# Hybrid layer: gated FFN, linear attention beside sliding-window attention, second FFN

A Trainium2 kernel in raw Bass, and a series of changes to it. Each change is traced through the code, then its result is given.

The kernel runs a gated feed-forward block, then gated linear attention (GLA) and sliding-window attention (SWA) side by side, then an output projection and a second feed-forward block. Weight units stream through four `raw` slots; ACT and DVE split each into a high and a low part, and PE adds three products per k tile in PSUM. During the 19 input tiles the engines also walk a shared schedule of gaps `g`, in which GLA scores are built level by level (`level_scores`, `level_take`) and 16 SWA passes are pipelined. DVE evicts PSUM into `proj`, ACT applies table functions, and Pool takes part of the residual work. Each engine has one program, and counted semaphores such as `proj_evicted`, `lv_taken`, `gg_silu` and `norm_summed` order them.

## The inputs

The reference program's inputs, by name, type and shape:

~~~text
x: float32 [1, 512, 1024]
meta_tokens: float32 [16, 1024]
ffn1_pre_norm: float32 [1, 1024]
ffn1_w_gate: float32 [1, 1024, 2816]
ffn1_w_up: float32 [1, 1024, 2816]
ffn1_w_down: float32 [1, 2816, 1024]
ffn1_post_norm: float32 [1, 1024]
mix_pre_norm: float32 [1, 1024]
w_in: float32 [1, 1024, 2320]
gla_w_a2: float32 [1, 16, 256]
gla_b_a: float32 [1, 256]
gla_out_norm: float32 [1, 128]
swa_sinks: float32 [1, 8]
swa_out_norm: float32 [1, 512]
w_out: float32 [1, 1024, 1024]
mix_post_norm: float32 [1, 1024]
ffn2_pre_norm: float32 [1, 1024]
ffn2_w_gate: float32 [1, 1024, 2816]
ffn2_w_up: float32 [1, 1024, 2816]
ffn2_w_down: float32 [1, 2816, 1024]
ffn2_post_norm: float32 [1, 1024]
~~~

## The kernel

This version passes the check below. Parts that the changes do not touch are left out, as marked.

~~~python
from contextlib import ExitStack
import numpy as np
import concourse.bass as bass
from concourse import mybir
F32 = mybir.dt.float32
F32R = mybir.dt.float32r
U32 = mybir.dt.uint32
ALU = mybir.AluOpType
ACT = mybir.ActivationFunctionType
AX_X = mybir.AxisListType.X
P = 128
D_MODEL = 1024
SEQ = 512
N_META = 16
L = SEQ + N_META
D_FF = 2816
EPS = 1e-6
KD = D_MODEL // P
KF = D_FF // P
KH = KF // 2
GLA_HEADS, GLA_DK, GLA_DV, GATE_RANK = 4, 64, 128, 16
GLA_TAU = 16.0
SWA_HEADS, KV_HEADS, HEAD_DIM = 8, 2, 64
GROUP = SWA_HEADS // KV_HEADS
ROPE_THETA = 10000.0
NEG = -1e30
C = 128
NC = SEQ // C
SPAN = N_META + 2 * C
LEVELS = [64, 32, 16, 8, 4, 2, 1]
T_GA, T_GK, T_GQ, T_SV, T_SK, T_SQ, T_GV, T_GG = 0, 1, 3, 5, 6, 7, 11, 15
N_IN = 19
UP_UNITS, DOWN_UNITS = 2 * KF, 2 * KD
U_UP1 = 0
U_DOWN1 = U_UP1 + UP_UNITS
U_IN = U_DOWN1 + DOWN_UNITS
U_OUT = U_IN + N_IN
U_UP2 = U_OUT + KD
U_DOWN2 = U_UP2 + UP_UNITS
N_UNITS = U_DOWN2 + DOWN_UNITS
RAW, OPS = 4, 2
W_UP, W_DOWN = KD * P, KH * P
V_PRE1, V_POST1, V_PREM, V_POSTM, V_PRE2, V_POST2 = (KD * n for n in range(6))
V_SWA = 6 * KD
V_GLA = V_SWA + 4
V_BA = V_GLA + 1
V_SINK = V_BA + 2
V_EPS = V_SINK + SWA_HEADS
N_VEC = V_EPS + 2
N_PRE1, N_POST1, N_PREM, N_SWA, N_GLA, N_POSTM, N_PRE2, N_POST2 = 0, 1, 3, 4, 5, 6, 8, 9
BEFORE = {N_PRE1: 0, N_PREM: 1, N_PRE2: 3}
POST = {N_POST1: 0, N_POSTM: 1, N_POST2: 2}
HALVED = [1, 2, 1]
BLOCKS = 4
LEAD_LAG, SUM_STEP, SPREAD_STEP = (KD, KD - 2), 3, 5
POOL_TILES = (3, 6)
PAIR, PASSES = 2, NC * KV_HEADS * 2
def whole_tiles_before(post):
    return sum(KD - n for n in HALVED[:post])
def halves_before(post):
    return 2 * sum(HALVED[:post])
def norm_copies(norm):
    return norm + 1 - 2 * (norm > N_GLA)
def hybrid_layer(nc, x_t, vecs, up1, down1, w_in, w_a2, w_out, up2, down2, cos_t, sin_t, ident, select, band,
                 level_mask, out):
    ctx = ExitStack()
    with ctx:
        def sb(name, shape, dt, stack=ctx):
            return stack.enter_context(nc.sbuf_tensor(name, shape, dt))
        def sem(name):
            return ctx.enter_context(nc.semaphore(name))
# ... lines 72 to 137 left out
        ps = ctx.enter_context(nc.psum_tensor("ps", [P, 8, 512], F32))
# ... lines 139 to 171 left out
        out_dve, out_pool, stored = sem("out_dve"), sem("out_pool"), sem("stored")
        def f32(ap):
            return ap.bitcast(F32)
        def unit(base, j, i=0):
            return base + j + RAW * i, (base + j) % RAW, (base + j) // RAW + i, (base + j) % OPS
        def in_psum(bank, n_tok):
            return ps[:, bank:bank + 2, 0:L // 2] if n_tok == L else ps[:, bank, 0:SEQ]
        def row(ap, n_tok):
            return ap.rearrange("p (b n) -> p b n", b=2) if n_tok == L else ap[:, 0:SEQ]
        def tokens(n_tok):
            return slice(L - n_tok, L)
        def half_cols(half, n_tok):
            return slice(half * (n_tok // 2), (half + 1) * (n_tok // 2))
        def h_cols(half, n_tok):
            start = L - n_tok + half * (n_tok // 2)
            return slice(start, start + n_tok // 2)
        def pool_tiles_before(k):
            return sum(n < k for n in POOL_TILES)
        def in_bank(j):
            return 2 * j if j < 3 else 2 * ((j - 3) % 2)
# ... lines 192 to 198 left out
        gk, gq = proj[:, 0:2, :], proj[:, 2:4, N_META:L]
        gv, gg = proj[:, 4:8, :], proj[:, 12:16, N_META:L]
        sk, sv = kv2[:, 0, :], kv2[:, 1, :]
        sq_heads = proj[:, 8:12, N_META:L]
        o_gla = proj[:, 0:4, 0:SEQ]
        o_swa = sq_heads
        z_log_t = attn[:, 0:2 * L].rearrange("p (t n) -> p t n", t=2)
        z_min = k_out[:, :, :]
        state = k_out[:, :, 0:SEQ].rearrange("p t (c n) -> p t c n", c=NC)
        attn_heads = attn[:, :].rearrange("p (h n) -> p h n", h=GLA_HEADS)
        GAP_Z = 2 * 3 + 1
        GAP_B, GAP_DECAY, GAP_LV = GAP_Z + 2, GAP_Z + 3, 2 * 6 + 1
        GAP_TURN = GAP_LV + len(LEVELS) + 1
        GAP_SWA = GAP_TURN + 1
        assert GAP_SWA + PASSES == 2 * N_IN
        FREE = slice(3 * P, 4 * P)
        v_work = {}
        for n in range(4):
            for b in (0, 2):
# ... lines 218 to 223 left out
        def v_done(g):
            return sum(other < g for other in v_work)
        def swa_pass(p):
            return p // (NC * KV_HEADS), (p // KV_HEADS) % NC, p % KV_HEADS
        block = ctx.enter_context(nc.Block())
        @block.sync
        def _(sp):
            def load(src, base, j, width, i=0):
                u, slot, turn, _ = unit(base, j, i)
                if base + j >= RAW:
                    sp.wait_ge(lo_split, u - RAW + 1)
                sp.dma_start(raw[:, slot, 0:width], src[j + RAW * i]).then_inc(raw_landed[slot], 16)
            def stream(src, base, count, width, first=0):
# ... lines 237 to 240 left out
                for j in range(first + RAW * rounds, count):
                    load(src, base, j, width)
            sp.dma_start(vec[:, :], vecs).then_inc(vec_landed, 16)
            load(up1, U_UP1, 0, W_UP)
            for k in range(KD):
# ... lines 246 to 254 left out
            stream(w_in, U_IN, 4, W_UP)
            sp.wait_ge(unit_used, U_IN)
            for dst, src in ((cos_s[:, :], cos_t), (sin_s[:, :], sin_t), (wa2_s[:, :], w_a2),
                             (band_s[:, :, :], band), (lmask[:, :, :], level_mask)):
                sp.dma_start(dst, src).then_inc(table_landed, 16)
            stream(w_in, U_IN, N_IN, W_UP, first=4)
            stream(w_out, U_OUT, KD, W_UP)
# ... lines 262 to 273 left out
        def _(pe):
# ... lines 275 to 292 left out
            def half_k_tile(slot, k, xh, xl, kx_, dst, half, n_tok, first, last):
                wh, wl = w_hi[:, slot, k * P:(k + 1) * P], w_lo[:, slot, k * P:(k + 1) * P]
                cols = half_cols(half, n_tok)
                pe.matmul(dst, wh, xh[:, kx_, cols], start=first, stop=False)
                pe.matmul(dst, wh, xl[:, kx_, cols], start=False, stop=False)
                return pe.matmul(dst, wl, xh[:, kx_, cols], start=False, stop=last)
# ... lines 299 to 380 left out
            def spread(norm, n_tok, bank, rows=BLOCKS):
# ... lines 382 to 392 left out
                mm.then_inc(norm_spread, 1)
            def pre_sum(norm, n_tok, bank):
                if norm == N_PRE1:
                    pe.wait_ge(select_landed, 32)
                pe.wait_ge(summed, (KD - 1) * (BEFORE[norm] + (1 if norm == N_PRE1 else 2)))
                block_sums(norm, [sumsq], n_tok, bank)
            def ffn_up(base, tile0, xh, xl, n_tok, norm):
                def tile(t, j, q, i=0):
                    pe.wait_ge(gu_evicted, tile0 + t - 1)
                    products(base, j, i, xh, xl, 0, KD, 4 * q, n_tok)
                    products(base, j + 1, i, xh, xl, 0, KD, 4 * q + 2, n_tok)
# ... lines 404 to 436 left out
            def gate_logits():
                pe.wait_ge(table_landed, 16 * 5)
                pe.wait_ge(proj_evicted, 3)
                for t in range(2):
                    for n in range(2):
                        mm = pe.matmul(ps[:, 4 + 2 * t + n, 0:L // 2], wa2_s[:, t * P:(t + 1) * P],
                                       ga[:, n * L // 2:(n + 1) * L // 2], start=True, stop=True)
                mm.then_inc(z_done, 1)
            def level_scores(lv):
                diagonal = lv == len(LEVELS)
                if not diagonal:
                    pe.wait_ge(lv_k_ready, lv + 1)
                    pe.wait_ge(lv_q_ready, lv + 1)
                if lv:
                    pe.wait_ge(lv_taken, lv)
                for head in range(GLA_HEADS):
                    rows = slice(64 * (head % 2), 64 * (head % 2) + 64)
                    for c in range(NC):
                        cols = slice(c * C, (c + 1) * C)
                        if diagonal:
                            kl, ql = gk[rows, head // 2, N_META + c * C:N_META + (c + 1) * C], gq[rows, head // 2, cols]
                        else:
                            kl, ql = lv_k[rows, lv % 2, head // 2, cols], lv_q[rows, lv % 2, head // 2, cols]
                        mm = pe.matmul(ps[:, 4 + head, cols], kl, ql, start=True, stop=True)
                mm.then_inc(lv_scored, 1)
            def turn_early():
                pe.wait_ge(lv_taken, len(LEVELS) + 1)
                pe.wait_ge(k_out_ready, 1)
                for b in range(NC):
                    pe.transpose(ps[:, 4, b * P:(b + 1) * P], sv[:, N_META + b * C:N_META + (b + 1) * C], ident_s[:, :])
                pe.transpose(ps[0:N_META, 5, 0:P], sv[:, 0:N_META], ident_s[:, :])
                for c in range(NC - 1):
                    for t in range(2):
                        col = (c % 2) * 2 * P + t * P
                        pe.transpose(ps[:, 6 + c // 2, col:col + P], k_out[:, t, N_META + c * C:N_META + (c + 1) * C],
                                     ident_s[:, :])
                for t in range(2):
                    mm = pe.transpose(ps[0:N_META, 7, (2 + t) * P:(3 + t) * P], k_out[:, t, 0:N_META], ident_s[:, :])
                mm.then_inc(turned, 1)
            def gla_work(kind, n, b):
                if kind == "blocks":
                    pe.wait_ge(proj_evicted, T_GV + n + 1)
                    for i in range(2):
                        at = N_META + (b + i) * C
# ... lines 481 to 490 left out
            def swa_scores(p):
# ... lines 492 to 495 left out
                else:
                    pe.wait_ge(turned_out, 1)
                    pe.wait_ge(kx_ready, 1 + 2 * NC)
                if v_done(GAP_SWA + p):
                    pe.wait_ge(v_taken, v_done(GAP_SWA + p))
# ... lines 501 to 518 left out
            def swa_values(p):
# ... lines 520 to 524 left out
                if c:
                    pe.matmul(dst, vs_tok[:, c, cols], p_t[:, :, 0, :], start=False, stop=False)
                pe.matmul(dst, vs_tok[:, c + 1, cols], p_t[:, :, 1, :], start=False, stop=True).then_inc(pv_done, 1)
            def gap_first(g):
                if g == 2 * 2:
# ... lines 530 to 535 left out
            def gap(g):
                if g == GAP_Z:
                    gate_logits()
                if 0 <= g - GAP_LV <= len(LEVELS):
                    level_scores(g - GAP_LV)
                if g == GAP_TURN:
                    turn_early()
                p = g - GAP_SWA
                if 0 <= p - 2:
                    swa_turn(p - 2)
                if 0 <= p < PASSES:
                    swa_scores(p)
# ... lines 548 to 550 left out
            for j in range(2, N_IN):
                if j == 2:
                    pe.wait_ge(r_ready, norm_copies(N_POST1 + 1))
                elif j < 5:
                    pe.wait_ge(proj_evicted, j - 2)
                else:
                    pe.wait_ge(proj_evicted, j - 1)
                products(U_IN, j, 0, xb_hi, xb_lo, 0, KD, in_bank(j), L, after={
                    1: lambda: gap_first(2 * j), 3: lambda: gap(2 * j),
                    5: lambda: gap_first(2 * j + 1), 7: lambda: gap(2 * j + 1)})
            def gla_output(head):
                rows = slice(64 * (head % 2), 64 * (head % 2) + 64)
                if head == 0:
                    pe.wait_ge(v_taken, len(v_work) - 1)
                    pe.wait_ge(q_in_ready, 1)
                    pe.wait_ge(proj_evicted, N_IN)
                for c in range(NC):
                    cols = slice(c * C, (c + 1) * C)
                    pe.matmul(ps[:, head, cols], vtok[:, c + 1, head * P:(head + 1) * P], attn_heads[:, head, cols],
                              start=True, stop=False)
                    if head == 0 and c == NC - 1:
                        pe.wait_ge(v_taken, len(v_work))
                    mm = pe.matmul(ps[:, head, cols], state[rows, head // 2, c, :], q_in[rows, head // 2, cols],
                                   start=False, stop=True)
                mm.then_inc(og_done, 1)
            gap_first(2 * N_IN)
            gla_output(0)
            gap(2 * N_IN)
# ... lines 579 to 583 left out
            gla_output(3)
            pe.wait_ge(swa_summed, 1 + 2 * NC)
            block_sums(N_SWA, [swa_sq[:, 0, :]], SEQ, 6)
            for head in range(GLA_HEADS):
# ... lines 588 to 592 left out
            def cat_arrived(k):
                if k == 0:
                    pe.wait_ge(og_taken, GLA_HEADS)
                if k == 1:
                    spread(N_GLA, SEQ, 1, rows=GLA_HEADS * NC)
                pe.wait_ge(cat_ready, k + 1)
            def out_tile(t, n):
                pe.wait_ge(y_evicted, KD + t - 1)
                pe.wait_ge(lo_split, U_OUT + t + 1)
                for k in range(KD):
                    mm = k_tile((U_OUT + n) % OPS, k, cat_hi, cat_lo, k, 2 * n, SEQ, k == 0, k == KD - 1)
                mm.then_inc(unit_used, 1)
# ... lines 605 to 614 left out
        def _(act):
            def split_hi(base, j, width, i=0):
                u, raw_slot, turn, slot = unit(base, j, i)
                if base + j >= OPS:
                    act.wait_ge(unit_used, u - OPS + 1)
                act.wait_ge(raw_landed[raw_slot], 16 * (turn + 1))
                act.activation(w_hi[:, slot, 0:width], raw[:, raw_slot, 0:width], ACT.Copy).then_inc(hi_split, 1)
            def root(norm, w, bank, n_feat, rows=BLOCKS, half_step=False):
                act.wait_ge(norm_summed, norm + 1)
                if norm >= 2:
                    act.wait_ge(norm_spread, norm - 1)
                col = V_EPS + half_step
                act.activation(stat[0:rows, norm % 2, 0:w], ps[0:rows, bank, 0:w], ACT.Sqrt,
                               bias=vec[0:rows, col:col + 1], scale=(4.0 if half_step else 1.0) / n_feat).then_inc(rms_ready, 1)
            def preload_sqrt():
                act.activation(small_root[:, :], carry[:, 0:1], ACT.Sqrt).then_inc(act_step, 1)
            def operand_tile(k):
                act.activation(xa_hi[:, k, :], h[:, k, :], ACT.Copy, scale=vec[:, V_PRE1 + k:V_PRE1 + k + 1]).then_inc(x_hi, 1)
                if k >= 3:
                    act.wait_ge(summed, k - 2)
                act.activation(sq[:, k % 2, :] if k else sumsq[:, :], h[:, k, :], ACT.Square).then_inc(squared, 1)
            def half_operand(norm, half, k, n_tok, xh, v0):
                before, turn = pool_tiles_before(k), BEFORE[norm] - 1 + half
                if k in POOL_TILES:
                    act.wait_ge(h_pool, len(POOL_TILES) * turn + before + 1)
                else:
                    act.wait_ge(h_updated, (KD - len(POOL_TILES)) * turn + k - before + 1)
                act.activation(xh[:, k, half_cols(half, n_tok)], h[:, k, h_cols(half, n_tok)], ACT.Copy,
                               scale=vec[:, v0 + k:v0 + k + 1]).then_inc(x_hi, 1)
            def half_square(half, k, n_tok, squares):
                cols = half_cols(half, n_tok)
                act.activation(squares[:, k, cols], h[:, k, h_cols(half, n_tok)], ACT.Square).then_inc(squared, 1)
            def hidden_tile(tile0, t, hi, n_tok):
                act.wait_ge(gate_scaled, tile0 + t + 1)
                act.activation(gate[:, 0:n_tok], gate[:, 0:n_tok], ACT.Silu).then_inc(silu_done, 1)
                act.wait_ge(hid_written, tile0 + t + 1)
                act.activation(hi[:, t, :], up[:, 0:n_tok], ACT.Copy).then_inc(hid_hi, 1)
# ... lines 652 to 676 left out
            def result_tile(d, y, v0, norm, used, n_tok):
# ... lines 678 to 682 left out
                src = in_psum(2 * (d % 2), n_tok)
                act.activation(row(sq[:, d % 2, :] if d else sumsq, n_tok), src, ACT.Square).then_inc(y_squared, 1)
                act.activation(row(y[:, d, :], n_tok), src, ACT.Copy, scale=vec[:, v0 + d:v0 + d + 1]).then_inc(y_evicted, 1)
            def half_result(half, y, v0, norm, used, n_tok):
                post = POST[norm]
# ... lines 688 to 700 left out
            def half_root(norm, half, n_tok, half_step):
                root(norm + half, n_tok // BLOCKS, 4 + 2 * half, D_MODEL, rows=2, half_step=half_step)
# ... lines 703 to 727 left out
            def gate_logs():
                act.wait_ge(z_done, 1)
                for t in range(2):
                    act.activation(row(z_log_t[:, t, :], L), in_psum(4 + 2 * t, L), ACT.Abs,
                                   bias=vec[:, V_BA + t:V_BA + t + 1]).then_inc(z_log, 1)
            def gate_logs_rest():
                act.wait_ge(z_log, 2)
                act.activation(z_log_t, z_log_t, ACT.Exp, scale=-1.0).then_inc(z_log, 1)
                act.wait_ge(z_log, 3)
                act.activation(z_log_t, z_log_t, ACT.Ln, bias=1.0).then_inc(z_log, 1)
# ... lines 738 to 743 left out
            def level_decays(lv):
                m = LEVELS[lv]
                act.wait_ge(lv_diff, lv + 1)
                d = decay[:, :, :].rearrange("p t (n x) -> p (t n) x", x=2 * m)
                act.activation(d[:, :, 0:m], d[:, :, 0:m], ACT.Exp, scale=-1 / GLA_TAU).then_inc(act_step, 1)
                act.activation(d[:, :, m:2 * m], d[:, :, m:2 * m], ACT.Exp, scale=1 / GLA_TAU).then_inc(lv_exp, 1)
            def take_turned():
                act.wait_ge(turned, 1)
                act.activation(vs_tok[:, 1:NC + 1, :], ps[:, 4, :].rearrange("p (b n) -> p b n", b=NC), ACT.Copy)\
                   .then_inc(act_step, 1)
                act.activation(vs_tok[0:N_META, 0, :], ps[0:N_META, 5, 0:P], ACT.Copy).then_inc(act_step, 1)
                act.activation(ktok[:, 1:NC, :], ps[:, 6:8, :].rearrange("p b (c n) -> p (b c) n", c=2)[:, 0:NC - 1, :],
                               ACT.Copy).then_inc(act_step, 1)
                act.activation(ktok[0:N_META, 0, :], ps[0:N_META, 7, 2 * P:4 * P], ACT.Copy).then_inc(turned_out, 1)
            def swa_out(p):
# ... lines 759 to 762 left out
                heads = slice(PAIR * pair, PAIR * pair + PAIR)
                act.activation(swa_sq[rows, heads, cols], src, ACT.Square).then_inc(act_step, 1)
                act.activation(o_swa[rows, heads, cols], src, ACT.Copy).then_inc(pv_evicted, 1)
            def swa_evict(p):
                act.wait_ge(p_turned, p + 1)
                src = ps[:, 6, :].rearrange("p (n b t) -> p n b t", n=PAIR, b=2)
                if swa_pass(p)[1]:
                    act.activation(p_t[:, :, :, :], src, ACT.Copy).then_inc(act_step, 1)
                else:
                    act.activation(p_t[:, :, 1, :], src[:, :, 1, :], ACT.Copy).then_inc(act_step, 1)
                act.activation(p_tm[:, :, :], ps[0:N_META, 7, 0:PAIR * C].rearrange("p (n t) -> p n t", n=PAIR),
                               ACT.Copy).then_inc(p_taken, 1)
            def swa_exp(p):
                act.wait_ge(s_max, p + 1)
                for n in range(PAIR):
                    act.activation(scores[:, p % 3, n, :], scores[:, p % 3, n, :], ACT.Exp,
                                   bias=small[:, p % 3, 0, n:n + 1], accum_out=small[:, p % 3, 1, n:n + 1])\
                       .then_inc(act_step, 1)
                act.activation(small[:, p % 3, 2, :], small[:, p % 3, 2, :], ACT.Exp).then_inc(s_exp, 1)
            def gap(g):
                j, p = g // 2, g - GAP_SWA
                if 0 <= p - 3:
                    swa_out(p - 3)
                if 0 <= p - 1 < PASSES:
                    swa_exp(p - 1)
                if g % 2 and j < N_IN:
                    split_hi(U_IN, j + 2, W_UP)
                if g == 2 * 2:
                    root(N_PREM, L // BLOCKS, 6, D_MODEL)
                if g == GAP_Z:
                    gate_logs()
                if g == GAP_Z + 1:
                    gate_logs_rest()
                if g == GAP_DECAY:
                    chunk_decays()
                    level_decays(0)
                if g == GAP_DECAY + 2:
                    level_decays(1)
                if 0 <= g - GAP_LV < len(LEVELS) - 2:
                    level_decays(g - GAP_LV + 2)
                if g == GAP_TURN:
                    take_turned()
                if 0 <= p - 2 < PASSES:
                    swa_evict(p - 2)
            act.wait_ge(carry_set, 1)
            preload_sqrt()
            act.wait_ge(vec_landed, 16)
            for k in range(KD):
                if k < 2:
                    split_hi(U_UP1, k, W_UP)
                act.wait_ge(x_landed[k], 16)
                operand_tile(k)
            ffn_up(U_UP1, 0, hid1_hi, L, N_PRE1)
            ffn_down(U_DOWN1, y1, V_POST1, N_POST1, L)
            to_next_stage(N_POST1, N_PREM, U_IN, L, y1, V_POST1, xb_hi, V_PREM, squares1, True)
            split_hi(U_IN, 2, W_UP)
            split_hi(U_IN, 3, W_UP)
            for g in range(2 * 2, 2 * N_IN):
                gap(g)
            gap(2 * N_IN)
            act.wait_ge(proj_evicted, N_IN)
            act.activation(gg, gg, ACT.Silu).then_inc(gg_silu, 1)
            gap(2 * N_IN + 1)
            for head in range(GLA_HEADS):
                if head == GLA_HEADS - 2:
                    gap(2 * N_IN + 2)
                act.wait_ge(og_done, head + 1)
                act.activation(gla_sq[:, head, :], ps[:, head, :], ACT.Square).then_inc(og_squared, 1)
            preload_sqrt()
            root(N_SWA, C, 6, SWA_HEADS * HEAD_DIM)
            for k in range(KD):
                if k == 2:
                    root(N_GLA, C, 7, GLA_DV, rows=GLA_HEADS * NC)
                act.wait_ge(cat_raw, k + 1)
                src = o_swa[:, k, :] if k < 4 else o_gla[:, k - 4, :]
                act.activation(cat_hi[:, k, :], src, ACT.Copy).then_inc(cat_hi_done, 1)
            for d in range(KD - 2):
                split_hi(U_OUT, d + 2, W_UP)
                result_tile(d, y2, V_POSTM, N_POSTM, U_OUT + d + 1, SEQ)
            to_next_stage(N_POSTM, N_PRE2, U_UP2, SEQ, y2, V_POSTM, xc_hi, V_PRE2, squares2, False)
            ffn_up(U_UP2, KF, hid2_hi, SEQ, N_PRE2)
            ffn_down(U_DOWN2, y3, V_POST2, N_POST2, SEQ)
# ... lines 845 to 848 left out
        def _(dve):
            steps = [0]
            def link(ins):
                steps[0] += 1
                ins.then_inc(dve_step, 1)
                dve.wait_ge(dve_step, steps[0])
            def split_lo(base, j, width, i=0):
                u, raw_slot, _, slot = unit(base, j, i)
                dve.wait_ge(hi_split, u + 1)
                dve.tensor_tensor(w_lo[:, slot, 0:width], raw[:, raw_slot, 0:width], f32(w_hi[:, slot, 0:width]),
                                  ALU.subtract).then_inc(lo_split, 1)
            def reciprocal(norm, w, rows=BLOCKS):
                dve.wait_ge(rms_ready, norm + 1)
                dve.reciprocal(stat[0:rows, norm % 2, 0:w], stat[0:rows, norm % 2, 0:w]).then_inc(norm_ready, 1)
            def take_r(norm, n_tok, bank):
                dve.wait_ge(norm_spread, norm + 1)
                dve.tensor_copy(row(rnorm, n_tok), in_psum(bank, n_tok)).then_inc(r_ready, 1)
                dve.wait_ge(r_ready, norm_copies(norm))
            def low_part(k):
                dve.wait_ge(x_hi, k + 1)
                dve.scalar_tensor_tensor(out=xa_lo[:, k, :], in0=h[:, k, :], scalar=vec[:, V_PRE1 + k:V_PRE1 + k + 1],
                                         in1=f32(xa_hi[:, k, :]), op0=ALU.mult, op1=ALU.subtract).then_inc(x_ready, 1)
            def half_low_part(norm, half, k, n_tok, xh, xl, v0):
                dve.wait_ge(x_hi, KD * (BEFORE[norm] + half) + k + 1)
                cols = half_cols(half, n_tok)
                dve.scalar_tensor_tensor(out=xl[:, k, cols], in0=h[:, k, h_cols(half, n_tok)],
                                         scalar=vec[:, v0 + k:v0 + k + 1], in1=f32(xh[:, k, cols]),
                                         op0=ALU.mult, op1=ALU.subtract).then_inc(x_ready, 1)
            def half_take_r(norm, half, n_tok):
                dve.wait_ge(norm_spread, norm + half + 1)
                dve.tensor_copy(rnorm[:, half_cols(half, n_tok)], ps[:, 5 + 2 * half, 0:n_tok // 2]).then_inc(r_ready, 1)
                dve.wait_ge(r_ready, norm_copies(norm + half))
            def residual_tiles(y, half, n_tok, done, between, behind=0):
                cols = half_cols(half, n_tok)
                for k in range(KD + behind):
                    own = k < KD and k not in POOL_TILES
                    if own:
                        dve.tensor_tensor(y[:, k, cols], y[:, k, cols], rnorm[:, cols], ALU.mult).then_inc(dve_step, 1)
                        steps[0] += 1
                        scaled = steps[0]
# ... lines 889 to 893 left out
            def add_half_squares(norm, half, n_tok):
                post, cols = POST[norm], half_cols(half, n_tok)
                for n in range(HALVED[post]):
                    at = halves_before(post) + half * HALVED[post] + n
                    dve.wait_ge(half_squared, at + 1)
                    if n:
                        dve.wait_ge(half_summed, at)
# ... lines 901 to 919 left out
                def second(k):
                    if k >= 2:
                        half_low_part(pre, 1, k - 2, n_tok, xh, xl, v_pre)
# ... lines 923 to 934 left out
            def hidden_tile(base, tile0, t, q, hi, lo, n_tok):
                dve.wait_ge(unit_used, base + 2 * t + 2)
                dve.tensor_tensor(row(gate, n_tok), in_psum(4 * q, n_tok), row(rnorm, n_tok), ALU.mult).then_inc(gate_scaled, 1)
                dve.tensor_tensor(row(up, n_tok), in_psum(4 * q + 2, n_tok), row(rnorm, n_tok), ALU.mult).then_inc(gu_evicted, 1)
                dve.wait_ge(gu_evicted, tile0 + t + 1)
                dve.wait_ge(silu_done, tile0 + t + 1)
                dve.tensor_tensor(up[:, 0:n_tok], up[:, 0:n_tok], gate[:, 0:n_tok], ALU.mult).then_inc(hid_written, 1)
                dve.wait_ge(hid_hi, tile0 + t + 1)
                dve.tensor_tensor(lo[:, t, :], up[:, 0:n_tok], f32(hi[:, t, :]), ALU.subtract).then_inc(hid_ready, 1)
# ... lines 944 to 971 left out
            def ffn_down(base, norm, n_tok):
                for d in range(KD - 1):
                    split_lo(base, 2 * d + 2, W_DOWN)
                    split_lo(base, 2 * d + 3, W_DOWN)
                    add_squares(norm, d, n_tok)
            def in_evict(j):
                dve.wait_ge(unit_used, U_IN + j + 1)
                src, dst = in_psum(in_bank(j), L), in_dst[j]
                if j == T_SK or T_SQ <= j < T_GV:
                    if j == T_SK:
                        dve.wait_ge(tables_scaled, 2)
                    link(dve.tensor_tensor(row(gate, L), src, row(sin_s, L), ALU.mult))
                    link(dve.stream_shuffle(up[:, :], gate[:, :], [(n + 16) % 32 for n in range(32)]))
                    link(dve.tensor_tensor(row(dst, L), src, row(cos_s, L), ALU.mult))
                    dve.tensor_tensor(dst, dst, up[:, :], ALU.add).then_inc(proj_evicted, 1)
                    dve.wait_ge(proj_evicted, j + 1)
                elif T_GQ <= j < T_GQ + 2:
                    dve.scalar_tensor_tensor(out=row(dst, L), in0=src, scalar=GLA_DK ** -0.5, in1=row(rnorm, L),
                                             op0=ALU.mult, op1=ALU.mult).then_inc(proj_evicted, 1)
                else:
                    dve.tensor_tensor(row(dst, L), src, row(rnorm, L), ALU.mult).then_inc(proj_evicted, 1)
            def z_minimum():
                dve.wait_ge(z_log, 2)
                for t in range(2):
                    dve.tensor_scalar(row(z_min[:, t, :], L), in_psum(4 + 2 * t, L), vec[:, V_BA + t:V_BA + t + 1], 0.0,
                                      ALU.add, ALU.min).then_inc(z_read, 1)
                dve.wait_ge(z_read, 2)
            def sum_log_a():
# ... lines 1000 to 1026 left out
            def level_queries(lv):
                m = LEVELS[lv]
                dve.wait_ge(lv_exp, lv + 1)
                if lv < 2:
                    dve.wait_ge(lv_zeroed, 2)
                else:
                    dve.wait_ge(lv_scored, lv - 1)
                half = [ap.rearrange("p t (n x) -> p t n x", x=2 * m)[:, :, :, m:2 * m]
                        for ap in (lv_q[:, lv % 2, :, :], gq, decay[:, :, :])]
                dve.tensor_tensor(half[0], half[1], half[2], ALU.mult).then_inc(lv_q_ready, 1)
            def level_take(lv):
                dve.wait_ge(lv_scored, lv + 1)
                if lv == 0:
                    dve.wait_ge(attn_zeroed, 1)
                m = LEVELS[lv] if lv < len(LEVELS) else 0
                size = 2 * m or C
                a, n = GLA_HEADS * NC, C // size
                dst, src = [ap.rearrange("p (a n x) -> p a n x", a=a, x=size)[:, :, :, m:size]
                            for ap in (attn[:, :], ps[:, 4:8, :].rearrange("p h n -> p (h n)"))]
                mask = lmask[:, lv:lv + 1, :].rearrange("p a (n x) -> p a n x", x=size)[:, :, :, m:size]
                dve.copy_predicated(dst, mask.broadcast_to([P, a, n, size - m]), src).then_inc(lv_taken, 1)
                dve.wait_ge(lv_taken, lv + 1)
            def swa_mask(p):
                pair, c, g = swa_pass(p)
                sc = scores[:, p % 3, :, :]
                neg_max = small[:, p % 3, 0, :]
                sink = vec[:, V_SINK + GROUP * g + PAIR * pair:V_SINK + GROUP * g + PAIR * pair + PAIR]
                dve.wait_ge(s_done, p + 1)
                if p >= 3:
                    dve.wait_ge(p_turned, p - 2)
                which = min(c, 1)
                dve.scalar_tensor_tensor(out=sc, in0=ps[:, 4:4 + PAIR, 0:SPAN], scalar=HEAD_DIM ** -0.5,
                                         in1=band_s[:, which:which + 1, :].broadcast_to([P, PAIR, SPAN]),
                                         op0=ALU.mult, op1=ALU.add).then_inc(s_masked, 1)
                dve.wait_ge(s_masked, p + 1)
                link(dve.tensor_reduce(neg_max, sc, AX_X, ALU.max))
                link(dve.tensor_tensor(neg_max, neg_max, sink, ALU.max))
                link(dve.tensor_scalar(neg_max, neg_max, -1.0, None, ALU.mult))
                dve.tensor_tensor(small[:, p % 3, 2, :], sink, neg_max, ALU.add).then_inc(s_max, 1)
            def take_gla_work(kind, n, b):
                if kind == "blocks":
                    dve.tensor_copy(vtok[:, 1 + b:3 + b, n * P:(n + 1) * P], ps[:, 4:6, FREE]).then_inc(v_taken, 1)
                elif kind == "meta":
                    dst = vtok[0:N_META, 0, n * P:(n + 2) * P].rearrange("p (n x) -> p n x", n=2)
                    dve.tensor_copy(dst, ps[0:N_META, 4:6, FREE]).then_inc(v_taken, 1)
                elif n == 0:
                    dve.wait_ge(turned, 1)
                    dve.tensor_copy(state[:, :, 0, :], ps[:, 4:6, FREE]).then_inc(v_taken, 1)
                else:
                    dve.wait_ge(v_taken, v_done(2 * (T_GV + 6) + n))
                    for t in range(2):
                        ins = dve.scalar_tensor_tensor(out=state[:, t, n, :], in0=state[:, t, n - 1, :],
                                                       scalar=dec[:, t, n - 1:n], in1=ps[:, 4 + t, FREE],
                                                       op0=ALU.mult, op1=ALU.add)
                        if t == 0:
                            link(ins)
                    ins.then_inc(v_taken, 1)
            def swa_norm(p):
                rowsum, sink_exp = small[:, p % 3, 1, :], small[:, p % 3, 2, :]
                dve.wait_ge(s_exp, p + 1)
                link(dve.tensor_tensor(rowsum, rowsum, sink_exp, ALU.add))
                link(dve.reciprocal(rowsum, rowsum))
                for n in range(PAIR):
                    ins = dve.tensor_scalar(scores[:, p % 3, n, :], scores[:, p % 3, n, :], rowsum[:, n:n + 1], None, ALU.mult)
                    if n < PAIR - 1:
                        link(ins)
                ins.then_inc(s_normed, 1)
            def gap(g):
                j, p = g // 2, g - GAP_SWA
                if g == 2 * 2:
                    reciprocal(N_PREM, L // BLOCKS)
                    take_r(N_PREM, L, 6)
                    in_evict(0)
                    in_evict(1)
                if g % 2 and j < N_IN:
                    in_evict(j)
                if 0 <= p - 1 < PASSES:
                    swa_norm(p - 1)
                late_split = g in (GAP_DECAY + 1, 2 * N_IN - 1)
                if g % 2 and j < N_IN and not late_split:
                    split_lo(U_IN, j + 2, W_UP)
                if g == GAP_Z:
                    z_minimum()
                if g == GAP_B:
                    sum_log_a()
                if g == GAP_DECAY:
                    key_differences()
                    level_differences(0)
                if g == GAP_DECAY + 1:
                    dve.wait_ge(proj_evicted, T_GQ + 2)
                    level_queries(0)
                    split_lo(U_IN, j + 2, W_UP)
                if g == GAP_DECAY + 2:
                    level_differences(1)
                    level_queries(1)
                if 0 <= g - GAP_LV <= len(LEVELS):
                    lv = g - GAP_LV
                    if lv + 2 < len(LEVELS):
                        level_differences(lv + 2)
                    level_take(lv)
                    if lv + 2 < len(LEVELS):
                        level_queries(lv + 2)
                if 0 <= p < PASSES:
                    swa_mask(p)
                if g in v_work:
                    take_gla_work(*v_work[g])
                if g == 2 * N_IN - 1:
                    split_lo(U_IN, j + 2, W_UP)
            link(dve.memset(carry[:, :], 1.0))
            dve.memset(carry[:, 0:SEQ:C], 0.0).then_inc(carry_set, 1)
            dve.wait_ge(carry_set, 1)
            dve.wait_ge(vec_landed, 16)
            for k in range(KD):
                if k < 2:
                    split_lo(U_UP1, k, W_UP)
                low_part(k)
            ffn_up(U_UP1, 0, hid1_hi, hid1_lo, L, N_PRE1)
            ffn_down(U_DOWN1, N_POST1, L)
            to_next_stage(N_POST1, N_PREM, U_IN, L, y1, xb_hi, xb_lo, V_PREM)
            split_lo(U_IN, 2, W_UP)
            split_lo(U_IN, 3, W_UP)
            for g in range(2 * 2, 2 * N_IN):
                gap(g)
            gap(2 * N_IN)
            dve.wait_ge(gg_silu, 1)
            link(dve.tensor_scalar(gg, gg, vec[:, V_GLA:V_GLA + 1], None, ALU.mult))
            for head in range(GLA_HEADS):
                dve.wait_ge(og_squared, head + 1)
                dve.tensor_tensor(o_gla[:, head, :], ps[:, head, :], gg[:, head, :], ALU.mult).then_inc(og_taken, 1)
            def cat_low(k):
                src = o_swa[:, k, :] if k < 4 else o_gla[:, k - 4, :]
                dve.wait_ge(cat_hi_done, k + 1)
                dve.tensor_tensor(cat_lo[:, k, :], src, f32(cat_hi[:, k, :]), ALU.subtract).then_inc(cat_ready, 1)
            reciprocal(N_SWA, C)
            dve.wait_ge(norm_spread, N_SWA + 1)
            for n in range(4):
                dve.scalar_tensor_tensor(out=o_swa[:, n, :], in0=o_swa[:, n, :], scalar=vec[:, V_SWA + n:V_SWA + n + 1],
                                         in1=ps[:, 6, :], op0=ALU.mult, op1=ALU.mult).then_inc(cat_raw, 1)
                if n == 1:
                    reciprocal(N_GLA, C, rows=GLA_HEADS * NC)
                if n:
                    cat_low(n - 1)
            cat_low(3)
            dve.wait_ge(norm_spread, N_GLA + 1)
            dve.wait_ge(og_taken, GLA_HEADS)
            for head in range(GLA_HEADS):
                dve.tensor_tensor(o_gla[:, head, :], o_gla[:, head, :], ps[:, 1 + 2 * head, :], ALU.mult).then_inc(cat_raw, 1)
                if head:
                    cat_low(4 + head - 1)
            cat_low(KD - 1)
            for d in range(KD - 2):
# ... lines 1178 to 1183 left out
            for half in range(2):
# ... lines 1185 to 1189 left out
                for n in range(len(own_tiles) + 1):
                    if n < len(own_tiles):
                        y = y3[:, own_tiles[n], cols]
                        dve.tensor_tensor(y, y, rnorm[:, cols], ALU.mult).then_inc(y3_scaled, 1)
                    if n:
                        dve.wait_ge(y3_scaled, len(own_tiles) * half + n)
# ... lines 1196 to 1203 left out
        def _(pool):
# ... lines 1205 to 1210 left out
            def half_residual(norm, half, y, n_tok, done):
                pool.wait_ge(r_ready, norm_copies(norm + half))
                cols, to = half_cols(half, n_tok), h_cols(half, n_tok)
                for n, k in enumerate(POOL_TILES):
                    pool.tensor_tensor(y[:, k, cols], y[:, k, cols], rnorm[:, cols], ALU.mult).then_inc(y_scaled, 1)
                    pool.wait_ge(y_scaled, len(POOL_TILES) * (2 * POST[norm] + half) + n + 1)
                    pool.tensor_tensor(h[:, k, to], h[:, k, to], y[:, k, cols], ALU.add).then_inc(done, 1)
            def to_next_stage(post, pre, n_tok, y, squares):
                def add(half, tiles):
                    cols = half_cols(half, n_tok)
                    pool.wait_ge(norm_summed, post + half + 1)
                    for k in tiles:
                        add_square(pre, cols, half, k, lambda n: squares[:, n, cols])
# ... lines 1224 to 1300 left out
def kernel(**inputs):
# ... lines 1302 to 1304 left out
    def tiles(w, k_tiles):
        return w.reshape(k_tiles, P, w.shape[1] // P, P).transpose(2, 1, 0, 3)
    def up_units(gate, up):
        both = np.stack([tiles(gate, KD), tiles(up, KD)], 1)
        return np.ascontiguousarray(both.reshape(UP_UNITS, P, W_UP))
    def down_units(w):
        t = tiles(w, KF).reshape(KD, P, 2, KH, P).transpose(0, 2, 1, 3, 4)
        return np.ascontiguousarray(t.reshape(DOWN_UNITS, P, W_DOWN))
    def columns(v):
        return v.reshape(-1, P).T
    def heads_side_by_side(w, axis):
        shape = w.shape
        w = np.moveaxis(w, axis, 0).reshape(KV_HEADS, GROUP, HEAD_DIM, -1).transpose(1, 0, 2, 3)
        return np.moveaxis(w.reshape((SWA_HEADS * HEAD_DIM,) + tuple(np.delete(shape, axis))), 0, axis)
    def halves_exchangeable(w):
        w = w.reshape(D_MODEL, -1, 2, 2, HEAD_DIM // 4).transpose(0, 1, 3, 2, 4)
        return w.reshape(D_MODEL, -1)
# ... lines 1322 to 1349 left out
    aps = [nc.dram_tensor(name, v.shape, mybir.dt.from_np(v.dtype), kind="ExternalInput").ap()
           for name, v in arrays.items()]
    out = nc.dram_tensor("out", (P, KD, SEQ), F32, kind="ExternalOutput").ap()
# ... lines 1353 to 1357 left out
~~~

## The check

Each version is built for the chip and then run in the instruction-level simulator with its race detector on. The run must end, and the outputs must be finite and agree with the reference within bounds. A version can fail by a data race (a PSUM bank conflict among them), a semaphore race, a deadlock, NaN or inf, wrong values, a read of memory that it has not written, or a refusal by the build. The simulator fills memory that was never written with NaN and refuses most reads of bytes that still belong to an earlier tile.

## Change 1, to the kernel above

~~~diff
--- before.py
+++ after.py
@@ -627,7 +627,7 @@
                 act.activation(stat[0:rows, norm % 2, 0:w], ps[0:rows, bank, 0:w], ACT.Sqrt,
                                bias=vec[0:rows, col:col + 1], scale=(4.0 if half_step else 1.0) / n_feat).then_inc(rms_ready, 1)
             def preload_sqrt():
-                act.activation(small_root[:, :], carry[:, 0:1], ACT.Sqrt).then_inc(act_step, 1)
+                act.activation(small_root[:, :], vec[:, V_EPS:V_EPS + 1], ACT.Sqrt).then_inc(act_step, 1)
             def operand_tile(k):
                 act.activation(xa_hi[:, k, :], h[:, k, :], ACT.Copy, scale=vec[:, V_PRE1 + k:V_PRE1 + k + 1]).then_inc(x_hi, 1)
                 if k >= 3:
@@ -804,8 +804,6 @@
                     take_turned()
                 if 0 <= p - 2 < PASSES:
                     swa_evict(p - 2)
-            act.wait_ge(carry_set, 1)
-            preload_sqrt()
             act.wait_ge(vec_landed, 16)
             for k in range(KD):
                 if k < 2:
@@ -821,8 +819,9 @@
                 gap(g)
             gap(2 * N_IN)
             act.wait_ge(proj_evicted, N_IN)
-            act.activation(gg, gg, ACT.Silu).then_inc(gg_silu, 1)
+            act.activation(gg[:, 0:2, :], gg[:, 0:2, :], ACT.Silu).then_inc(gg_silu, 1)
             gap(2 * N_IN + 1)
+            act.activation(gg[:, 2:4, :], gg[:, 2:4, :], ACT.Silu).then_inc(gg_silu, 1)
             for head in range(GLA_HEADS):
                 if head == GLA_HEADS - 2:
                     gap(2 * N_IN + 2)
@@ -1098,7 +1097,7 @@
                     take_r(N_PREM, L, 6)
                     in_evict(0)
                     in_evict(1)
-                if g % 2 and j < N_IN:
+                if g % 2 and j < N_IN and g != GAP_LV:
                     in_evict(j)
                 if 0 <= p - 1 < PASSES:
                     swa_norm(p - 1)
@@ -1126,6 +1125,8 @@
                     level_take(lv)
                     if lv + 2 < len(LEVELS):
                         level_queries(lv + 2)
+                if g == GAP_LV:
+                    in_evict(j)
                 if 0 <= p < PASSES:
                     swa_mask(p)
                 if g in v_work:
@@ -1148,7 +1149,7 @@
             for g in range(2 * 2, 2 * N_IN):
                 gap(g)
             gap(2 * N_IN)
-            dve.wait_ge(gg_silu, 1)
+            dve.wait_ge(gg_silu, 2)
             link(dve.tensor_scalar(gg, gg, vec[:, V_GLA:V_GLA + 1], None, ALU.mult))
             for head in range(GLA_HEADS):
                 dve.wait_ge(og_squared, head + 1)
@@ -1162,10 +1163,10 @@
             for n in range(4):
                 dve.scalar_tensor_tensor(out=o_swa[:, n, :], in0=o_swa[:, n, :], scalar=vec[:, V_SWA + n:V_SWA + n + 1],
                                          in1=ps[:, 6, :], op0=ALU.mult, op1=ALU.mult).then_inc(cat_raw, 1)
+                if n:
+                    cat_low(n - 1)
                 if n == 1:
                     reciprocal(N_GLA, C, rows=GLA_HEADS * NC)
-                if n:
-                    cat_low(n - 1)
             cat_low(3)
             dve.wait_ge(norm_spread, N_GLA + 1)
             dve.wait_ge(og_taken, GLA_HEADS)
~~~

The change makes `preload_sqrt` read `vec`, drops its first call with the `carry_set` wait, splits the Silu of `gg`, moves `in_evict` at `GAP_LV` behind the level work, and swaps `cat_low` with `reciprocal(N_GLA)`. Two things are to be checked: whether `in_evict(j)` at `GAP_LV` leaves all waits acyclic, and whether both halves of `gg` are ready without ACT's intervening `gap` waiting on DVE's later work.

`GAP_LV` is 13, so j is 6 and the moved call evicts tile `T_SK`. It adds the seventh count of `proj_evicted`, which PE's loop asks for before tile 8; tiles 6 and 7 ask for 5 and 6. Ahead of it on DVE now stand `split_lo(U_IN, j + 2, W_UP)`, which through `split_hi` waits for PE's tile 6, and `level_take(0)`, which waits for `level_scores(0)`, issued inside tile 6. `level_queries(2)` needs ACT's `level_decays(2)`, behind that same `split_hi`. All of it precedes tile 8, and tile 7 writes banks 0 and 1, not tile 6's 2 and 3. The waits are acyclic.

Each Silu raises `gg_silu`, and DVE waits for 2, so both halves are written before it scales `gg`. Between them, ACT's `gap(39)` has p = 17 and runs `swa_out(14)` and `swa_evict(15)`. DVE's last part of these passes, `swa_norm(15)`, runs in `gap(2 * N_IN)`, ahead of its `gg_silu` wait.

The printed `preload_sqrt` call follows the `vec_landed` wait. `cat_low(0)` waits for ACT's first `cat_hi` tile, which stands ahead of `root(N_GLA, ...)` and needs `cat_raw` 1, already raised.

Verdict: it passes the check.

Result: the version passed the check.

## Change 2, on top of change 1

~~~diff
--- before.py
+++ after.py
@@ -205,6 +205,8 @@
         z_log_t = attn[:, 0:2 * L].rearrange("p (t n) -> p t n", t=2)
         z_min = k_out[:, :, :]
         state = k_out[:, :, 0:SEQ].rearrange("p t (c n) -> p t c n", c=NC)
+        def place(head):
+            return head % 2 * 2 + head // 2
         attn_heads = attn[:, :].rearrange("p (h n) -> p h n", h=GLA_HEADS)
         GAP_Z = 2 * 3 + 1
         GAP_B, GAP_DECAY, GAP_LV = GAP_Z + 2, GAP_Z + 3, 2 * 6 + 1
@@ -447,17 +449,21 @@
                 if not diagonal:
                     pe.wait_ge(lv_k_ready, lv + 1)
                     pe.wait_ge(lv_q_ready, lv + 1)
-                if lv:
-                    pe.wait_ge(lv_taken, lv)
+                if lv >= 2:
+                    pe.wait_ge(lv_taken, lv if diagonal else lv - 1)
                 for head in range(GLA_HEADS):
                     rows = slice(64 * (head % 2), 64 * (head % 2) + 64)
                     for c in range(NC):
                         cols = slice(c * C, (c + 1) * C)
                         if diagonal:
                             kl, ql = gk[rows, head // 2, N_META + c * C:N_META + (c + 1) * C], gq[rows, head // 2, cols]
+                            dst = ps[:, 4 + place(head), cols]
                         else:
-                            kl, ql = lv_k[rows, lv % 2, head // 2, cols], lv_q[rows, lv % 2, head // 2, cols]
-                        mm = pe.matmul(ps[:, 4 + head, cols], kl, ql, start=True, stop=True)
+                            m, at = LEVELS[lv], (head // 2 * NC + c) * C // 2
+                            kl = lv_k[rows, lv % 2, head // 2, cols]
+                            ql = lv_q[rows, lv % 2, head // 2, cols].rearrange("p (n x) -> p n x", x=2 * m)[:, :, m:2 * m]
+                            dst = ps[:, 4 + 2 * (lv % 2) + head % 2, at:at + C // 2].rearrange("p (n x) -> p n x", x=m)
+                        mm = pe.matmul(dst, kl, ql, start=True, stop=True)
                 mm.then_inc(lv_scored, 1)
             def turn_early():
                 pe.wait_ge(lv_taken, len(LEVELS) + 1)
@@ -566,7 +572,7 @@
                     pe.wait_ge(proj_evicted, N_IN)
                 for c in range(NC):
                     cols = slice(c * C, (c + 1) * C)
-                    pe.matmul(ps[:, head, cols], vtok[:, c + 1, head * P:(head + 1) * P], attn_heads[:, head, cols],
+                    pe.matmul(ps[:, head, cols], vtok[:, c + 1, head * P:(head + 1) * P], attn_heads[:, place(head), cols],
                               start=True, stop=False)
                     if head == 0 and c == NC - 1:
                         pe.wait_ge(v_taken, len(v_work))
@@ -627,7 +633,7 @@
                 act.activation(stat[0:rows, norm % 2, 0:w], ps[0:rows, bank, 0:w], ACT.Sqrt,
                                bias=vec[0:rows, col:col + 1], scale=(4.0 if half_step else 1.0) / n_feat).then_inc(rms_ready, 1)
             def preload_sqrt():
-                act.activation(small_root[:, :], vec[:, V_EPS:V_EPS + 1], ACT.Sqrt).then_inc(act_step, 1)
+                act.activation(small_root[:, :], carry[:, 0:1], ACT.Sqrt).then_inc(act_step, 1)
             def operand_tile(k):
                 act.activation(xa_hi[:, k, :], h[:, k, :], ACT.Copy, scale=vec[:, V_PRE1 + k:V_PRE1 + k + 1]).then_inc(x_hi, 1)
                 if k >= 3:
@@ -804,6 +810,8 @@
                     take_turned()
                 if 0 <= p - 2 < PASSES:
                     swa_evict(p - 2)
+            act.wait_ge(carry_set, 1)
+            preload_sqrt()
             act.wait_ge(vec_landed, 16)
             for k in range(KD):
                 if k < 2:
@@ -1040,8 +1048,10 @@
                 m = LEVELS[lv] if lv < len(LEVELS) else 0
                 size = 2 * m or C
                 a, n = GLA_HEADS * NC, C // size
-                dst, src = [ap.rearrange("p (a n x) -> p a n x", a=a, x=size)[:, :, :, m:size]
-                            for ap in (attn[:, :], ps[:, 4:8, :].rearrange("p h n -> p (h n)"))]
+                bank = 4 + 2 * (lv % 2) if m else 4
+                dst = attn[:, :].rearrange("p (a n x) -> p a n x", a=a, x=size)[:, :, :, m:size]
+                src = ps[:, bank:bank + (2 if m else 4), :].rearrange("p h n -> p (h n)")\
+                    .rearrange("p (a n x) -> p a n x", a=a, x=size - m)
                 mask = lmask[:, lv:lv + 1, :].rearrange("p a (n x) -> p a n x", x=size)[:, :, :, m:size]
                 dve.copy_predicated(dst, mask.broadcast_to([P, a, n, size - m]), src).then_inc(lv_taken, 1)
                 dve.wait_ge(lv_taken, lv + 1)
~~~

The change packs level scores into two alternating pairs of PSUM banks, orders heads by `place` in `level_scores` and `gla_output`, relaxes the `lv_taken` wait, and restores the early `preload_sqrt` on `carry`. Two things are to be checked: whether the `lv_taken` waits keep PE off banks `level_take` has yet to read, and whether `dst`, `src` and `attn_heads[:, place(head), cols]` agree on each head's position.

Level `lv` uses banks `4 + 2 * (lv % 2)` and the next one. From level 2 on PE waits for `lv_taken` at `lv - 1`, which `level_take(lv - 2)` raises, and the diagonal, which fills banks 4 to 7, waits for 7. Levels 0 and 1 follow `gate_logits` in these banks. They wait for `lv_q_ready`, which DVE raises after `z_minimum` has waited for `z_read` 2, and after `lv_exp`, which ACT raises behind its wait for `z_log` 2. Both readers are done. `lv_scored` rides on the last of 16 matmuls, and the Trainium skill's TensorE page states that matmuls complete in program order.

Over a pair's 1024 columns in pieces of 64, `dst` is piece `8 * (head % 2) + 4 * (head // 2) + c`, that is `4 * place(head) + c`. `level_take` uses one index a for `src` and `attn`, so the piece lands in slot `place(head)`; the diagonal's bank `4 + place(head)` matches. `gla_output` reads `attn_heads[:, place(head), cols]`, the same slot.

DVE raises `carry_set` after waiting only on its own `dve_step`, so ACT's first `preload_sqrt` starts.

Verdict: it passes the check.

Result: the version passed the check.

## Change 3, to the kernel above

~~~diff
--- before.py
+++ after.py
@@ -830,9 +830,8 @@
                 act.activation(gla_sq[:, head, :], ps[:, head, :], ACT.Square).then_inc(og_squared, 1)
             preload_sqrt()
             root(N_SWA, C, 6, SWA_HEADS * HEAD_DIM)
+            root(N_GLA, C, 7, GLA_DV, rows=GLA_HEADS * NC)
             for k in range(KD):
-                if k == 2:
-                    root(N_GLA, C, 7, GLA_DV, rows=GLA_HEADS * NC)
                 act.wait_ge(cat_raw, k + 1)
                 src = o_swa[:, k, :] if k < 4 else o_gla[:, k - 4, :]
                 act.activation(cat_hi[:, k, :], src, ACT.Copy).then_inc(cat_hi_done, 1)
@@ -985,9 +984,6 @@
                     link(dve.tensor_tensor(row(dst, L), src, row(cos_s, L), ALU.mult))
                     dve.tensor_tensor(dst, dst, up[:, :], ALU.add).then_inc(proj_evicted, 1)
                     dve.wait_ge(proj_evicted, j + 1)
-                elif T_GQ <= j < T_GQ + 2:
-                    dve.scalar_tensor_tensor(out=row(dst, L), in0=src, scalar=GLA_DK ** -0.5, in1=row(rnorm, L),
-                                             op0=ALU.mult, op1=ALU.mult).then_inc(proj_evicted, 1)
                 else:
                     dve.tensor_tensor(row(dst, L), src, row(rnorm, L), ALU.mult).then_inc(proj_evicted, 1)
             def z_minimum():
@@ -1098,7 +1094,7 @@
                     take_r(N_PREM, L, 6)
                     in_evict(0)
                     in_evict(1)
-                if g % 2 and j < N_IN:
+                if g % 2 and j < N_IN and g != GAP_LV:
                     in_evict(j)
                 if 0 <= p - 1 < PASSES:
                     swa_norm(p - 1)
@@ -1126,6 +1122,8 @@
                     level_take(lv)
                     if lv + 2 < len(LEVELS):
                         level_queries(lv + 2)
+                if g == GAP_LV:
+                    in_evict(j)
                 if 0 <= p < PASSES:
                     swa_mask(p)
                 if g in v_work:
@@ -1148,7 +1146,7 @@
             for g in range(2 * 2, 2 * N_IN):
                 gap(g)
             gap(2 * N_IN)
-            dve.wait_ge(gg_silu, 1)
+            dve.wait_ge(gg_silu, 2)
             link(dve.tensor_scalar(gg, gg, vec[:, V_GLA:V_GLA + 1], None, ALU.mult))
             for head in range(GLA_HEADS):
                 dve.wait_ge(og_squared, head + 1)
@@ -1162,10 +1160,10 @@
             for n in range(4):
                 dve.scalar_tensor_tensor(out=o_swa[:, n, :], in0=o_swa[:, n, :], scalar=vec[:, V_SWA + n:V_SWA + n + 1],
                                          in1=ps[:, 6, :], op0=ALU.mult, op1=ALU.mult).then_inc(cat_raw, 1)
+                if n:
+                    cat_low(n - 1)
                 if n == 1:
                     reciprocal(N_GLA, C, rows=GLA_HEADS * NC)
-                if n:
-                    cat_low(n - 1)
             cat_low(3)
             dve.wait_ge(norm_spread, N_GLA + 1)
             dve.wait_ge(og_taken, GLA_HEADS)
~~~

The change moves `root(N_GLA, ...)` ahead of the `cat_hi` loop, drops the `GLA_DK ** -0.5` factor from `in_evict`, moves `in_evict` at `GAP_LV`, raises DVE's `gg_silu` wait, and reorders `cat_low` and `reciprocal`. Two things are to be checked: whether ACT's increments bring `gg_silu` to 2, and whether the output stays within bounds with `gq` lacking that factor.

On ACT the line `act.activation(gg, gg, ACT.Silu).then_inc(gg_silu, 1)` is unchanged and runs once, after `proj_evicted` reaches `N_IN`. It brings `gg_silu` to 1. On DVE the wait is now `dve.wait_ge(gg_silu, 2)`, placed after `gap(2 * N_IN)`. The count falls one short, and DVE stops for good.

The missing `GLA_DK ** -0.5` multiplies `gq` by 8. Scores and the state term are linear in the query, so a GLA head grows by 8 as a whole. `root(N_GLA, ...)` is taken from the squares of that same output, so the factor cancels except against the epsilon. The `else` branch still raises `proj_evicted` once per tile, so no wait changes.

The stop decides. Behind it lie the gate scaling, the four `og_taken` increments, `reciprocal(N_SWA, C)` and every `cat_raw`. PE's `cat_arrived(0)` needs `og_taken` 4, the SWA norm needs the fifth `norm_ready`, and ACT's `cat_hi` loop needs `cat_raw` 1. ACT has no second Silu of `gg` left to issue, so nothing ever raises `gg_silu` to 2 and these engines stay parked.

Verdict: it deadlocks.

Result: the version deadlocked.

~~~text
DeadlockException: Deadlock detected!
simulate(): machine quiescent with 45 timeline(s) still parked — deadlock:
  core 0 I-3174: parked on DeviceAcquire { device: Engine { engine: PE, component: WAIT_STAGE }, role: OTHER, parts: DeviceParts { mask: 65535, mode: 0 } }
  core 0 I-3174: parked on SemWait { wait: SyncWait { sync_type: semaphore, id: 130, ant_name: Some("norm_ready"), wait_mode: sem_ge_imm, wait_value: Some(5), wait_reg: None }, receive_overhead_ns: 29 }
  core 0 I-3175: parked on DeviceAcquire { device: Engine { engine: PE, component: WAIT_STAGE }, role: OTHER, parts: DeviceParts { mask: 65535, mode: 0 } }
  core 0 I-3176: parked on DeviceAcquire { device: Engine { engine: PE, component: WAIT_STAGE }, role: OTHER, parts: DeviceParts { mask: 65535, mode: 0 } }
[cut]
~~~

## Change 4, to the kernel above

~~~diff
--- before.py
+++ after.py
@@ -830,9 +830,8 @@
                 act.activation(gla_sq[:, head, :], ps[:, head, :], ACT.Square).then_inc(og_squared, 1)
             preload_sqrt()
             root(N_SWA, C, 6, SWA_HEADS * HEAD_DIM)
+            root(N_GLA, C, 7, GLA_DV, rows=GLA_HEADS * NC)
             for k in range(KD):
-                if k == 2:
-                    root(N_GLA, C, 7, GLA_DV, rows=GLA_HEADS * NC)
                 act.wait_ge(cat_raw, k + 1)
                 src = o_swa[:, k, :] if k < 4 else o_gla[:, k - 4, :]
                 act.activation(cat_hi[:, k, :], src, ACT.Copy).then_inc(cat_hi_done, 1)
@@ -985,9 +984,6 @@
                     link(dve.tensor_tensor(row(dst, L), src, row(cos_s, L), ALU.mult))
                     dve.tensor_tensor(dst, dst, up[:, :], ALU.add).then_inc(proj_evicted, 1)
                     dve.wait_ge(proj_evicted, j + 1)
-                elif T_GQ <= j < T_GQ + 2:
-                    dve.scalar_tensor_tensor(out=row(dst, L), in0=src, scalar=GLA_DK ** -0.5, in1=row(rnorm, L),
-                                             op0=ALU.mult, op1=ALU.mult).then_inc(proj_evicted, 1)
                 else:
                     dve.tensor_tensor(row(dst, L), src, row(rnorm, L), ALU.mult).then_inc(proj_evicted, 1)
             def z_minimum():
~~~

The change moves `root(N_GLA, ...)` ahead of ACT's `cat_hi` loop and evicts the `T_GQ` tiles in `in_evict` without the factor `GLA_DK ** -0.5`. Two things are to be checked: whether the `N_GLA` normalisation of `o_gla` makes the result independent of that factor within the bounds, and whether `norm_summed` reaches `N_GLA + 1` without any work that ACT does in that loop.

Tiles 3 and 4 now take the `else` branch of `in_evict`: same `dst`, one `proj_evicted` increment, no factor 1/8. `T_GQ` is the only GLA query projection, so `lv_q`, the diagonal's `gq` and `q_in` all grow by 8. Scores, `copy_predicated` and both matmuls of `gla_output` are linear, so each head's output grows by 8 as a whole. ACT squares that output into `gla_sq`, and `root(N_GLA, ...)` divides by `GLA_DV` before the square root. The factor cancels; only `EPS` of 1e-6 weighs 64 times less, a relative shift of about `EPS / (2m)` at mean square m, which is 0.5e-2 even at m = 1e-4.

`root` waits for `norm_summed` 6 and `norm_spread` 4. The latter was reached when DVE ran `take_r(N_PREM, L, 6)`. The sum's operand `gla_sq` comes from four Squares ahead of both `root` calls, and `root(N_SWA, ...)`, which DVE's `reciprocal(N_SWA, C)` awaits, also stays ahead. The loop writes `cat_hi` and raises `cat_hi_done`, for which `cat_low` waits, later than either sum. No circle arises, and `reciprocal(N_GLA, ...)` finds `rms_ready` 6.

Verdict: it passes the check.

Result: the version passed the check.
